# A change to a kernel

A Trainium2 kernel in raw Bass. Each change is traced through the code before it is run; then its result is given, and at the end why.

## The inputs

From the reference program:

~~~python
D_MODEL = 1024
BATCH = 1
SEQ = 256
DEPTH = 1
GRID_W = 64
CTX_LEN = 256
HEAD_DIM = 64
A_HEADS = 8
A_KV_HEADS = 2
A_GROUP = A_HEADS // A_KV_HEADS
A_WIDTH = A_HEADS * HEAD_DIM
B_HEADS = 4
B_V_DIM = 2 * HEAD_DIM
B_WIDTH = B_HEADS * B_V_DIM
N_BRANCH = 2
A_Q_COLS = A_HEADS * HEAD_DIM
A_KV_COLS = A_KV_HEADS * HEAD_DIM
B_QK_COLS = B_HEADS * 2 * HEAD_DIM
IN_SPLIT = [A_Q_COLS, A_KV_COLS, A_KV_COLS, B_QK_COLS, B_QK_COLS, B_WIDTH, D_MODEL, D_MODEL]
IN_COLS = sum(IN_SPLIT)
IN_OFFSETS = [int(v) for v in np.cumsum(IN_SPLIT)[:-1]]
ROPE_THETA = 10000.0
AXIS_PAIRS = HEAD_DIM // 4
Q_BLOCK = 128
N_EXPERTS = 32
TOP_K = 4
D_EXPERT = D_MODEL
SWIGLU_LIMIT = 7.0
SWIGLU_ALPHA = 1.702
MOE_BLOCK = 128
N_MOD = 6
EPS = 1e-6
SUBLN_EPS = 1e-5
DEPTH_2 = 2
N_MIXERS = 4
F32 = jnp.float32
OUT_SCALE = 0.5
A_HEADS_2 = 4
A_DQK = 128
A_DV = 256
A_CHUNK = 64
A_IN = 2 * A_HEADS_2 * A_DQK + 2 * A_HEADS_2 * A_DV + 2 * A_HEADS_2
B_HEADS_2 = 8
B_DH = 128
B_BLOCK = 256
def setup_inputs(seed=0):
    out = dict(first_inputs(seed))
    for name, value in second_inputs(seed + 1).items():
        if name != "x":
            out[name + "_2"] = value
    return out
def setup_inputs(seed=0):
    import zlib
    import numpy as np
    out = dict(_drawn_inputs(seed))
    spreads = {}
    factors = {'norm_attn': 4.703,
     'q_norm_a': 8.0,
     'k_norm_a': 8.0,
     'q_norm_b': 7.121,
     'k_norm_b': 7.069,
     'lambda_q1': 4.512,
     'lambda_q2': 8.0,
     'lambda_k2': 4.711,
     'subln_b': 4.081,
     'router_b': 4.101,
     'b_gate': 8.0,
     'b_up': 8.0,
     'b_down': 8.0,
     'norm_mix_2': 4.642,
     'norm_ffn_2': 5.021,
     'a_g_out_2': 8.0,
     'b_g_q_2': 8.0,
     'b_g_k_2': 8.0}
    for name, (base, spread) in spreads.items():
        noise = np.random.default_rng([zlib.crc32(name.encode()), seed]).standard_normal(out[name].shape)
        drawn = base * np.exp(spread * noise) if base else spread * noise
        out[name] = jnp.asarray(drawn.astype(out[name].dtype))
    for name, factor in factors.items():
        out[name] = (out[name] * factor).astype(out[name].dtype)
    return out
~~~

## The kernel

This version passes the check below. Parts that the changes do not touch are left out, as marked.

~~~python
from contextlib import ExitStack
import math
import numpy as np
import concourse.bass as bass
import concourse.mybir as mybir
F32 = mybir.dt.float32
I32 = mybir.dt.int32
ALU = mybir.AluOpType
ACT = mybir.ActivationFunctionType
AX = mybir.AxisListType.X
T = 256
D = 1024
KT = 8
NE = 32
EPS = 1e-6
NEG = -1e30
LAM_INIT = 0.8 - 0.6 * math.exp(0.0)
DFF = 2816
FK = DFF // 128
SLOT = 4096
NSLOT = 6
CAP = 64
LIMIT = CAP
ARENA = 21248
PCOL = {}
_at = 0
for _name, _n in (("norm_attn", 8), ("qna", 1), ("kna", 1), ("qnb", 1), ("knb", 1), ("subln", 1),
                  ("norm_mlp", 8), ("c2", 16), ("b_ada", 96), ("b_gate", 256), ("b_up", 256),
                  ("norm_mix", 16), ("norm_ffn", 16), ("a_g_out", 8), ("gq", 1), ("gk", 1),
                  ("lam", 4), ("bi", 1), ("bf", 1)):
    PCOL[_name] = _at
    _at += _n
NP = _at
CCOL = {}
_at = 0
for _name, _n in (("ident", 128), ("ones", 128), ("blk", 128), ("r1", 128), ("r2", 128), ("swp", 128),
                  ("cos1", 256), ("sin1", 256), ("mask0", 256), ("mask1", 256), ("inv", 1), ("iota", 128)):
    CCOL[_name] = _at
    _at += _n
NCC = _at
def shape_constants():
    c = np.zeros((128, NCC), np.float32)
    def put(name, a):
        c[:, CCOL[name]:CCOL[name] + a.shape[1]] = a
    i = np.arange(128)
    put("ident", np.eye(128, dtype=np.float32))
    put("ones", np.ones((128, 128), np.float32))
    put("blk", (i[:, None] // 64 == i[None, :] // 64).astype(np.float32))
    r = np.zeros((128, 128), np.float32)
    r[i[1::2], i[0::2]] = -1.0
    r[i[0::2], i[1::2]] = 1.0
    put("r1", r)
    r = np.zeros((128, 128), np.float32)
    r[i[16:32], i[0:16]] = -1.0
    r[i[0:16], i[16:32]] = 1.0
    put("r2", r)
    put("swp", ((i[:, None] + 64) % 128 == i[None, :]).astype(np.float32))
    n = np.arange(T)
    inv = (1.0 / (np.float32(10000.0) ** (np.arange(16, dtype=np.float32) / np.float32(16)))).astype(np.float32)
    ang = np.concatenate([(n // 64).astype(np.float32)[:, None] * inv,
                          (n % 64).astype(np.float32)[:, None] * inv], axis=1)
    pair = (i % 64) // 2
    put("cos1", np.cos(ang.astype(np.float64)).astype(np.float32).T[pair])
    put("sin1", np.sin(ang.astype(np.float64)).astype(np.float32).T[pair])
    for q in range(2):
        put(f"mask{q}", np.where(n[None, :] <= i[:, None] + 128 * q, 0.0, NEG).astype(np.float32))
    iv = np.zeros(128, np.float32)
    half = (np.float32(500000.0) ** (-np.arange(16, dtype=np.float32) * np.float32(2.0 / 32))).astype(np.float32)
    iv[0:16] = half
    iv[16:32] = half
    put("inv", iv[:, None])
    put("iota", np.tile(np.arange(128, dtype=np.float32) % CAP, (128, 1)))
    return c
class Queue:
    def __init__(self, sem):
        self.sem, self.n, self.items, self.met = sem, 0, [], {}
    def _waits(self, needs):
        top = {}
        def walk(x):
            if x is None:
                return
            if isinstance(x, list):
                for y in x:
                    walk(y)
                return
            k = id(x[0])
            if x[1] > self.met.get(k, 0) and x[1] > top.get(k, (None, 0))[1]:
                top[k] = x
# ... lines 89 to 93 left out
    def __call__(self, fn, *needs):
        self.n += 1
        self.items.append((self._waits(needs), fn, self.sem, 1))
        return (self.sem, self.n)
    def dma(self, fn, sem, count, *needs):
        self.items.append((self._waits(needs), fn, sem, 16))
        return (sem, count)
    def last(self):
        return (self.sem, self.n)
    def wait(self, *needs):
        self.items.append((self._waits(needs), None, None, 0))
    def replay(self, eng):
        self.play(eng, self.items)
# ... lines 107 to 121 left out
class Ring:
    def __init__(self, aps):
        self.aps, self.free = aps, [(k, []) for k in range(len(aps))]
    def take(self):
        assert self.free, "no buffer of the ring is free"
        k, readers = self.free.pop(0)
        return k, self.aps[k], readers
    def give(self, k, *readers):
        self.free.append((k, list(readers)))
def pipeline(gens, width):
    gens, active = list(gens), []
    while gens or active:
        if gens and len(active) < width:
            active.append(gens.pop(0))
        still = []
        for g in active:
            try:
                next(g)
                still.append(g)
            except StopIteration:
                pass
        active = still
def build(nc, A, stage=99):
    with ExitStack() as ctx:
        def sb(name, shape, dt=F32):
            return ctx.enter_context(nc.sbuf_tensor(name, shape, dt))
        def sem(name):
            return ctx.enter_context(nc.semaphore(name))
# ... lines 150 to 161 left out
        PS = [ctx.enter_context(nc.psum_tensor(f"ps{i}", [128, 512], F32)) for i in range(8)]
# ... lines 163 to 166 left out
        def C(name, w=128, p=128):
            return con[0:p, CCOL[name]:CCOL[name] + w]
        def P(name, j=0, w=1, p=128):
            return par[0:p, PCOL[name] + j:PCOL[name] + j + w]
        nld = [0]
        def load(dst, src):
            nld[0] += 16
            act.dma(lambda e: e.dma_start(dst, src), s_ld, nld[0])
        at = [0]
        def alloc(cols, p=128):
            a = arena[0:p, at[0]:at[0] + cols]
            at[0] += cols
            assert at[0] <= ARENA, at[0]
            return a
        def alloc3(k, n, p=128):
            return alloc(k * n, p).rearrange("p (k n) -> p k n", k=k)
        smat = [0]
        def tiny(cols, p=128):
            a = small[0:p, smat[0]:smat[0] + cols]
            smat[0] += cols
            assert smat[0] <= 640, smat[0]
            return a
        def phase():
            ends = [pe.last(), dve.last(), act.last(), pool.last()]
            for q in (pe, dve, act, pool):
                q.wait(ends)
            at[0] = 0
            smat[0] = 0
# ... lines 195 to 204 left out
        ld = (s_ld, nld[0])
        slot_n = [0] * NSLOT
        slots = Ring([ringt[:, i, :] for i in range(NSLOT)])
        class Slot:
            def __init__(self, key, src, k, n):
                self.key = key
                self.k, ap, free = slots.take()
                self.ap = ap[:, 0:k * n].rearrange("p (k n) -> p k n", k=k)
                slot_n[self.k] += 16
                dst = self.ap
                self.tok = sp.dma(lambda e: e.dma_start(dst, src), s_slot[self.k], slot_n[self.k], free)
            def done(self, *toks):
                slots.give(self.k, *toks)
        early = []
        def wcols(w, c0, n=512, k0=0, k=8, ahead=False):
            key = (w.tensor.name, w.offset, c0, n, k0, k)
            if early and not ahead:
                assert early[0].key == key, (early[0].key, key)
                return early.pop(0)
            slot = Slot(key, w.rearrange("(k p) n -> p k n", p=128)[:, k0:k0 + k, c0:c0 + n], k, n)
            if ahead:
                early.append(slot)
            return slot
        queues = [pe, dve, act, pool, sp]
        def fork(flag, t_flag, limit, within, beyond, extra):
# ... lines 230 to 254 left out
            return end
        bank = Ring([p[:, :] for p in PS])
        def mms(out, pairs, *needs):
            pairs = list(pairs)
            def go(e):
                for i, (l, r) in enumerate(pairs):
                    m = e.matmul(out, l, r, start=i == 0, stop=i == len(pairs) - 1, skip_group_check=True)
                return m
            return pe(go, *needs)
        def tt(q, out, a, b, op, *needs):
            return q(lambda e: e.tensor_tensor(out, a, b, op), *needs)
        def ts(q, out, a, s1, s2, op0, op1, *needs):
            if op1 is None:
                return q(lambda e: e.tensor_scalar(out, a, s1, None, op0), *needs)
            return q(lambda e: e.tensor_scalar(out, a, s1, s2, op0, op1), *needs)
        def stt(out, a, s, b, op0, op1, *needs, acc=None):
            if acc is None:
                return dve(lambda e: e.scalar_tensor_tensor(out, a, s, b, op0, op1), *needs)
            return dve(lambda e: e.scalar_tensor_tensor(out, a, s, b, op0, op1, accum_out=acc), *needs)
        def af(out, a, func, *needs, **kw):
            return act(lambda e: e.activation(out, a, func, **kw), *needs)
        def inv_rms(out, ss_ps, ss_tok, n, eps, free):
            a = ts(dve, out, ss_ps, 1.0 / n, eps, ALU.mult, ALU.add, ss_tok, free)
            b = af(out, out, ACT.Sqrt, a)
            c = dve(lambda e: e.reciprocal(out, out), b)
            return c, a
        def norm_full(src, src_tok, rs, sqb, free):
            s = af(sqb[:, :, :], src, ACT.Square, src_tok, free)
            b, ps, fr = bank.take()
            m = mms(ps[:, 0:T], [(C("ones"), sqb[:, k, :]) for k in range(KT)], s, ld, fr)
            t, used = inv_rms(rs, ps[:, 0:T], m, D, EPS, free)
            bank.give(b, used)
            return t
        hx = alloc3(KT, T)
        hc = ctxT
        sq = alloc3(KT, T)
        mod = sb("mod", [128, 96])
        sc2 = tiny(16)
        t_silu = af(sc2, P("c2", 0, 16), ACT.Silu, ld)
        c2 = sc2.rearrange("p (k t) -> p k t", t=2)
        mod_tok = []
        def ada():
            for s in range(12):
                w = wcols(A["w_ada"][0], 512 * s)
                b, ps, fr = bank.take()
                for j in range(4):
                    m = mms(ps[:, 2 * j:2 * j + 2], [(w.ap[:, k, 128 * j:128 * j + 128], c2[:, k, :]) for k in range(KT)],
                            w.tok, t_silu, fr)
                w.done(m)
                t = tt(dve, mod[:, 8 * s:8 * s + 8], ps[:, 0:8], P("b_ada", 8 * s, 8), ALU.add, m, ld)
                bank.give(b, t)
                mod_tok.append(t)
        ada()
        def M(part, k, who=0):
            j = 2 * (8 * part + k) + who
            return mod[:, j:j + 1]
        ga1 = tiny(16)
        gm1 = tiny(8)
        m3 = mod[:, :].rearrange("p (c k t) -> p c k t", c=6, t=2)
        for who in range(2):
            g = ga1.rearrange("p (t k) -> p t k", t=2)[:, who, :]
            t_g = stt(g, m3[:, 1, :, who], 1.0, P("norm_attn", 0, 8), ALU.add, ALU.mult, mod_tok[-1], ld)
        def modulated(src, dst, rs, t_rs, gcol, shcol, t_g, scr):
            for k in range(KT):
                n, buf, fr = scr.take()
                a = stt(buf[:, 0:T], src[:, k, :], gcol(k), rs, ALU.mult, ALU.mult, t_rs, t_g, fr)
                b = af(dst[:, k, :], buf[:, 0:T], ACT.Identity, a, bias=shcol(k))
                scr.give(n, b)
            return b
        scrA = [alloc(512) for _ in range(6)]
        scr = Ring(scrA)
        rsx = alloc(T)
        rsc = alloc(T)
        t_rsx = norm_full(xT[:, :, :], ld, rsx, sq, None)
        t_rsc = norm_full(ctxT[:, :, :], ld, rsc, sq, pe.last())
        t_hx = modulated(xT, hx, rsx, t_rsx, lambda k: ga1[:, k:k + 1], lambda k: M(0, k, 0), t_g, scr)
        t_hc = modulated(ctxT, hc, rsc, t_rsc, lambda k: ga1[:, 8 + k:9 + k], lambda k: M(0, k, 1), t_g, scr)
        lam = tiny(1)
        nlam = tiny(1)
        lamt = tiny(4)
        b, ps, fr = bank.take()
        t = tt(dve, lamt[0:64, 0:2], P("lam", 0, 2, 64), P("lam", 2, 2, 64), ALU.mult, ld)
        t = mms(ps[:, 0:2], [(C("ones")[0:64, :], lamt[0:64, 0:2])], t, ld, fr)
        t = af(lamt[:, 2:4], ps[:, 0:2], ACT.Exp, t)
        bank.give(b, t)
        t = tt(dve, lam, lamt[:, 3:4], lamt[:, 2:3], ALU.subtract, t)
        t_lam = ts(dve, nlam, lam, -LAM_INIT, None, ALU.add, None, t)
        def head_norm(ps, tok, b, n, gcol, blk, div, dst, rot=None, needs=None):
            ks, s, fs = scr.take()
            kq, q, fq = scr.take()
            t1 = af(s[:, 0:n], ps[:, 0:n], ACT.Square, tok, fs)
            b2, ps2, fr2 = bank.take()
            m = mms(ps2[:, 0:n], [(blk, s[:, 0:n])], t1, fr2)
            yield
            t2, used = inv_rms(s[:, n:2 * n] if n <= 256 else s[:, 0:n], ps2[:, 0:n], m, div, EPS, None)
            rs = s[:, n:2 * n] if n <= 256 else s[:, 0:n]
            bank.give(b2, used)
            if rot is None:
                t3 = stt(dst, ps[:, 0:n], gcol, rs, ALU.mult, ALU.mult, t2, needs)
                bank.give(b, t3)
                scr.give(ks, t3)
                scr.give(kq)
                yield t3
                return
            R, cs, sn, t_rot = rot
            t3 = stt(q[:, 0:n], ps[:, 0:n], gcol, rs, ALU.mult, ALU.mult, t2, fq)
            bank.give(b, t3)
            yield
# ... lines 363 to 379 left out
        T_ = {}
        def run(gen, key):
            for t in gen:
                if t is not None:
                    T_[key] = t
                yield
        def qk_chunk(w, col, rhs, t_rhs, gcol, dst, rot, key, last=False):
            b, ps, fr = bank.take()
            m = mms(ps[:, 0:T], [(w.ap[:, k, col:col + 128], rhs[:, k, :]) for k in range(KT)], w.tok, t_rhs, fr)
            if last:
                w.done(m)
            yield
            yield from run(head_norm(ps, m, b, T, gcol, C("blk"), 64, dst, rot), key)
        W_in = A["w_in"][0]
        w0 = wcols(W_in, 0)
        w1 = wcols(W_in, 512)
        def v_tok(w, c0, n, rhs_tiles, dst, key, done=None):
            for j, (h, tk, q) in enumerate(rhs_tiles):
                b, ps, fr = bank.take()
                m = mms(ps[:, 0:n], [(h[:, k, 128 * q:128 * q + 128], w.ap[:, k, c0:c0 + n]) for k in range(KT)], w.tok, tk, fr)
                T_[key, j] = af(dst(j), ps[:, 0:n], ACT.Copy, m)
                bank.give(b, T_[key, j])
            return m
        four = [(hx, t_hx, 0), (hx, t_hx, 1), (hc, t_hc, 0), (hc, t_hc, 1)]
        pipeline([qk_chunk(w0, 128 * c, hx, t_hx, P("qna"), qa[:, c, :], rot1, ("qa", c), c == 3) for c in range(4)], 2)
        pipeline([qk_chunk(w1, 0, hx, t_hx, P("kna"), kA[:, 0:T], rot1, ("ka", 0)),
                  qk_chunk(w1, 0, hc, t_hc, P("kna"), kA[:, T:2 * T], None, ("ka", 1)),
                  qk_chunk(w1, 256, hx, t_hx, P("qnb"), qb[:, 0, :], rot1, ("qb", 0)),
                  qk_chunk(w1, 384, hx, t_hx, P("qnb"), qb[:, 1, :], rot1, ("qb", 1))], 2)
        m = v_tok(w1, 128, 128, four, lambda j: va[:, j, :], "va")
        w1.done(m)
        b, ps, fr = bank.take()
        m = mms(ps, [(C("swp"), kA)], T_["ka", 0], T_["ka", 1], fr)
        T_["kS"] = af(kS, ps, ACT.Copy, m)
        bank.give(b, T_["kS"])
        w2 = wcols(W_in, 1024)
        w3 = wcols(W_in, 1536)
        w4 = wcols(W_in, 2048)
        gens = [qk_chunk(w2, 0, hx, t_hx, P("qnb"), qb[:, 2, :], rot1, ("qb", 2)),
                qk_chunk(w2, 128, hx, t_hx, P("qnb"), qb[:, 3, :], rot1, ("qb", 3))]
        for c in range(4):
            w, col = (w2, 256 + 128 * c) if c < 2 else (w3, 128 * (c - 2))
            gens.append(qk_chunk(w, col, hx, t_hx, P("knb"), kb[:, c, 0:T], rot1, ("kb", c, 0)))
            gens.append(qk_chunk(w, col, hc, t_hc, P("knb"), kb[:, c, T:2 * T], None, ("kb", c, 1), c == 1))
        pipeline(gens, 2)
        m = v_tok(w3, 256, 256, four, lambda j: vb[:, j, 0:256], "vb0")
        w3.done(m)
        m = v_tok(w4, 0, 256, four, lambda j: vb[:, j, 256:512], "vb1")
        m_w4 = m
        yaT = alloc3(4, T)
        ybT = alloc3(4, T)
        PT = Ring([alloc3(4, T), sq[:, 0:4, :]])
        smcol = sb("smcol", [128, 256])
        smn = [0]
        def smc():
            smn[0] = (smn[0] + 1) % 64
            return smcol[:, 4 * smn[0]:4 * smn[0] + 4]
        def softmax(qap, kap, n, scale, tq, mask=None):
            b, ps, fr = bank.take()
            m = mms(ps[:, 0:n], [(qap, kap)], tq, fr)
            yield
            st = smc()
            src = ps[:, 0:n]
            kp, p, fp = scr.take()
            if mask is not None:
                m = tt(dve, p[:, 0:n], ps[:, 0:n], mask, ALU.add, m, fp)
                bank.give(b, m)
                src = p[:, 0:n]
            t = dve(lambda e: e.tensor_reduce(st[:, 0:1], src, AX, ALU.max), m)
            t = ts(dve, st[:, 1:2], st[:, 0:1], -scale, None, ALU.mult, None, t)
            t = af(p[:, 0:n], src, ACT.Exp, t, fp, bias=st[:, 1:2], scale=scale, accum_out=st[:, 2:3])
            if mask is None:
                bank.give(b, t)
            yield
            t = dve(lambda e: e.reciprocal(st[:, 3:4], st[:, 2:3]), t)
            yield (kp, p, st, t)
        def turn(p, tp, n, pt, qt, ftok):
            b, ps, fr = bank.take()
            def go(e):
                for j in range(n // 128):
                    mm = e.transpose(ps[:, 128 * j:128 * j + 128], p[:, 128 * j:128 * j + 128], C("ident"))
                return mm
            m = pe(go, tp, fr, ld)
            src = ps[:, 0:n].rearrange("p (j q) -> p j q", q=128)
            t = af(pt[:, 0:n // 128, 128 * qt:128 * qt + 128], src, ACT.Copy, m, ftok)
            bank.give(b, t)
            return m, t
        def last_of(gen):
            r = None
            for r in gen:
                if r is None:
                    yield
            return r
        def head_a(h):
            g, half = h // 4, 64 * (h % 2)
            K, tk = (kA, [T_["ka", 0], T_["ka", 1]]) if g == h % 2 else (kS, T_["kS"])
            kpt, pt, fpt = PT.take()
            ev = []
            for qt in range(2):
                kp, p, st, t = yield from last_of(softmax(
                    qa[half:half + 64, h // 2, 128 * qt:128 * qt + 128], K[half:half + 64, :], 512, 0.125,
                    [tk, T_["qa", h // 2]]))
                t = ts(dve, p, p, st[:, 3:4], None, ALU.mult, None, t)
                yield
                m, e = turn(p, t, 512, pt, qt, fpt)
                scr.give(kp, m)
                ev.append(e)
            yield
            b, ps, fr = bank.take()
            m = mms(ps[half:half + 64, 0:T], [(va[:, j, 64 * g:64 * g + 64], pt[:, j, :]) for j in range(4)],
                    ev, [T_["va", j] for j in range(4)], fr)
            PT.give(kpt, m)
            T_["ya", h] = af(yaT[half:half + 64, h // 2, :], ps[half:half + 64, 0:T], ACT.Copy, m)
            bank.give(b, T_["ya", h])
            yield
        pipeline([head_a(h) for h in range(8)], 2)
        def head_b(h):
            kpt, pt, fpt = PT.take()
            ev = []
            for qt in range(2):
                r = []
                for mm in range(2):
                    half = 64 * mm
                    r.append((yield from last_of(softmax(
                        qb[half:half + 64, h, 128 * qt:128 * qt + 128], kb[half:half + 64, h, :], 512, 0.125,
                        [T_["qb", h], T_["kb", h, 0], T_["kb", h, 1]]))))
                (k0, p0, s0, t0), (k1, p1, s1, t1) = r
                t = tt(dve, s1[:, 3:4], s1[:, 3:4], nlam, ALU.mult, t1, t_lam)
                t = ts(dve, p1, p1, s1[:, 3:4], None, ALU.mult, None, t)
                t = stt(p0, p0, s0[:, 3:4], p1, ALU.mult, ALU.add, t, t0)
                scr.give(k1, t)
                yield
                m, e = turn(p0, t, 512, pt, qt, fpt)
                scr.give(k0, m)
                ev.append(e)
            yield
            b, ps, fr = bank.take()
            m = mms(ps[:, 0:T], [(vb[:, j, 128 * h:128 * h + 128], pt[:, j, :]) for j in range(4)],
                    ev, [T_["vb0", j] for j in range(4)], [T_["vb1", j] for j in range(4)], fr)
            PT.give(kpt, m)
            ks, s, fs = scr.take()
            t = af(s[:, 0:T], ps[:, 0:T], ACT.Square, m, fs)
            b2, ps2, fr2 = bank.take()
            m = mms(ps2[:, 0:T], [(C("ones"), s[:, 0:T])], t, fr2)
            yield
            t, used = inv_rms(s[:, T:2 * T], ps2[:, 0:T], m, 128, 1e-5, None)
            bank.give(b2, used)
            t = stt(s[:, 0:T], ps[:, 0:T], P("subln"), s[:, T:2 * T], ALU.mult, ALU.mult, t)
            bank.give(b, t)
            T_["yb", h] = ts(dve, ybT[:, h, :], s[:, 0:T], 1.0 - LAM_INIT, None, ALU.mult, None, t)
            scr.give(ks, T_["yb", h])
            yield
        pipeline([head_b(h) for h in range(4)], 2)
        att = [pe.last(), dve.last(), act.last()]
        sga = ctxT
        sgb = kb.rearrange("p k n -> p (k n)").rearrange("p (k n) -> p k n", k=8)
        w5 = wcols(W_in, 2560)
        w6 = wcols(W_in, 3072)
        w7 = wcols(W_in, 3584)
        w8 = wcols(W_in, 4096, 256)
        gcols = [(w4, 256), (w4, 384)] + [(w, 128 * j) for w in (w5, w6, w7) for j in range(4)] + [(w8, 0), (w8, 128)]
        for i, (w, col) in enumerate(gcols):
            b, ps, fr = bank.take()
            m = mms(ps[:, 0:T], [(w.ap[:, k, col:col + 128], hx[:, k, :]) for k in range(KT)], w.tok, fr, m_w4)
            if i in (1, 5, 9, 13, 15):
                w.done(m)
            dst = (sga if i < 8 else sgb)[:, i % 8, :]
            t = af(dst, ps[:, 0:T], ACT.Sigmoid, m, att)
            bank.give(b, t)
            T_["g", i] = t
        mg = sq
        for half in range(2):
            wa = wcols(A["w_oa"][0], 512 * half, 512, 0, 4)
            wb = wcols(A["w_ob"][0], 512 * half, 512, 0, 4)
            for j in range(4):
                c = 4 * half + j
                b, ps, fr = bank.take()
                m1 = mms(ps[:, 0:T], [(wa.ap[:, k, 128 * j:128 * j + 128], yaT[:, k, :]) for k in range(4)],
                         wa.tok, [T_["ya", h] for h in range(8)], fr)
                m2 = mms(ps[:, T:2 * T], [(wb.ap[:, k, 128 * j:128 * j + 128], ybT[:, k, :]) for k in range(4)],
                         wb.tok, [T_["yb", h] for h in range(4)])
                t1 = tt(dve, mg[:, c, :], ps[:, 0:T], sga[:, c, :], ALU.mult, m2, T_["g", c])
                kt_, u, fu = scr.take()
                t2 = tt(dve, u[:, 0:T], ps[:, T:2 * T], sgb[:, c, :], ALU.mult, m2, T_["g", 8 + c], fu)
                bank.give(b, t2)
                t3 = tt(dve, mg[:, c, :], mg[:, c, :], u[:, 0:T], ALU.add, t1, t2)
                scr.give(kt_, t3)
            wa.done(m1)
            wb.done(m2)
        def project_out(w_, K, src, t_src, gate, split=8):
            for half in range(2):
                ws = [wcols(w_, 512 * half, 512, k0, min(8, K - k0)) for k0 in range(0, K, 8)]
                for j in range(4):
                    c = 4 * half + j
                    b, ps, fr = bank.take()
                    prs = [(ws[k // 8].ap[:, k % 8, 128 * j:128 * j + 128], src[:, k, :]) for k in range(K)]
                    m = mms(ps[:, 0:T], prs, [w.tok for w in ws], t_src, fr)
                    if gate is None:
                        t = tt(dve, xT[:, c, :], ps[:, 0:T], xT[:, c, :], ALU.add, m)
                    else:
                        t = stt(xT[:, c, :], ps[:, 0:T], gate(c), xT[:, c, :], ALU.mult, ALU.add, m)
                    bank.give(b, t)
                for w in ws:
                    w.done(m)
            return t
        t_x = project_out(A["w_out"][0], KT, mg, t3, lambda c: M(2, c))
        def moe(t_x, following):
            phase()
            h2 = alloc3(KT, T)
            sq = alloc3(KT, T)
            scr = Ring([alloc(512) for _ in range(4)])
            rs = alloc(T)
            wT = alloc(T, NE)
            gm1 = tiny(8)
            t_g = stt(gm1, m3[:, 4, :, 0], 1.0, P("norm_mlp", 0, 8), ALU.add, ALU.mult)
            t_rs = norm_full(xT[:, :, :], t_x, rs, sq, None)
            t_h = modulated(xT, h2, rs, t_rs, lambda k: gm1[:, k:k + 1], lambda k: M(3, k), t_g, scr)
            tw, tm, Gs = [], [], []
            mT = alloc(T, NE)
            for q in range(2):
                b, ps, fr = bank.take()
                m = mms(ps[:, 0:NE], [(h2[:, k, 128 * q:128 * q + 128], rw[:, k, :]) for k in range(KT)], t_h, fr)
                L, E_, G, Q, R_ = (tiny(NE) for _ in range(5))
                m8, s = tiny(8), tiny(4)
                t = tt(dve, L, ps[:, 0:NE], rb[:, :], ALU.add, m)
                bank.give(b, t)
                t = dve(lambda e, m8=m8, L=L: e.max(m8, L), t)
                t0 = ts(dve, s[:, 0:1], m8[:, 0:1], -1.0, None, ALU.mult, None, t)
                te = af(E_, L, ACT.Exp, t0, bias=s[:, 0:1])
                t1 = dve(lambda e, G=G, L=L, m8=m8, s=s: e.tensor_scalar(
                    G, L, m8[:, 3:4], 0.0, ALU.is_gt, ALU.add, accum_out=s[:, 1:2]), t)
                t2 = ts(dve, Q, L, m8[:, 3:4], None, ALU.is_equal, None, t)
                t3 = dve(lambda e, R_=R_, Q=Q: e.tensor_tensor_scan(R_, Q, Q, 0.0, ALU.add, ALU.bypass), t2)
                t4 = ts(dve, R_, R_, s[:, 1:2], 4.0, ALU.add, ALU.is_le, t3, t1)
                t5 = tt(dve, Q, Q, R_, ALU.mult, t4)
                t6 = tt(dve, G, G, Q, ALU.add, t5)
                Wt = E_
                t7 = stt(Wt, G, 1.0, E_, ALU.mult, ALU.mult, t6, te, acc=s[:, 2:3])
# ... lines 618 to 654 left out
            Y = [PS[4 + c // 2][:, T * (c % 2):T * (c % 2) + T] for c in range(8)]
# ... lines 656 to 661 left out
            for q in range(2):
                for g in range(2):
                    b, ps, fr = bank.take()
                    def go(e, ps=ps, q=q, g=g):
                        for j in range(4):
                            m = e.transpose(ps[:, 128 * j:128 * j + 128],
                                            h2[:, 4 * g + j, 128 * q:128 * q + 128], C("ident"))
                        return m
                    m = pe(go, t_h, fr)
                    t_tok = af(htok[:, q, 512 * g:512 * g + 512], ps, ACT.Copy, m)
                    bank.give(b, t_tok)
            mark = at[0]
            def finish(m):
                for c in range(8):
                    stt(xT[:, c, :], Y[c], M(5, c), xT[:, c, :], ALU.mult, ALU.add, m)
                for args in following:
                    wcols(*args, ahead=True)
            def swiglu(out, ps, gsl, usl, ex, f, m, s, fs, scale_by, free):
                n = gsl.stop - gsl.start
                g, u = s[:, 0:n], s[:, T:T + n]
                t1 = ts(dve, g, ps[:, gsl], P("b_gate", 8 * ex + f), 7.0, ALU.add, ALU.min, m, fs)
                t2 = ts(dve, u, ps[:, usl], P("b_up", 8 * ex + f), 7.0, ALU.add, ALU.min, m, fs)
                t3 = af(out, g, ACT.Sigmoid, t1, free, scale=1.702)
                t4 = ts(dve, u, u, -7.0, 1.0, ALU.max, ALU.add, t2)
                if scale_by is not None:
                    t4 = tt(dve, u, u, scale_by[0], ALU.mult, t4, scale_by[1])
                t5 = tt(dve, g, g, u, ALU.mult, t4, t3)
                return tt(dve, out, out, g, ALU.mult, t5), t2
            def routed():
                at[0] = mark
                xgs = Ring([alloc3(KT, CAP) for _ in range(2)])
                aTs = Ring([alloc3(KT, CAP) for _ in range(2)])
                ygs = Ring([alloc(512) for _ in range(2)])
                PwTs = Ring([alloc(T) for _ in range(2)])
                Ss = Ring([alloc(6 * CAP) for _ in range(2)])
                guss = Ring([alloc3(3, D, CAP) for _ in range(2)])
                def gather(ex):
                    kS_, S, fS = Ss.take()
                    kx, xg, fx = xgs.take()
                    kp, PwT, fp = PwTs.take()
                    for q in range(2):
                        t1 = ts(dve, S[:, CAP * q:CAP * q + CAP], C("iota", CAP), posK[:, q, ex:ex + 1], None,
                                ALU.is_equal, None, t_pos, fS)
                    for q in range(2):
                        t2 = ts(dve, S[:, 2 * CAP * (q + 1):2 * CAP * (q + 2)], C("iota"), posK[:, q, ex:ex + 1],
                                Gs[q][0][:, ex:ex + 1], ALU.is_equal, ALU.mult, t_pos, fS)
                    b, ps, fr = bank.take()
                    def go(e):
                        for j in range(KT):
                            for q in range(2):
                                m = e.matmul(ps[:, CAP * j:CAP * j + CAP], htok[:, q, 128 * j:128 * j + 128],
                                             S[:, CAP * q:CAP * q + CAP], start=q == 0, stop=q == 1,
                                             skip_group_check=True)
                        return m
                    m = pe(go, t1, t_tok, fr)
                    t = af(xg[:, :, :], ps.rearrange("p (j s) -> p j s", j=KT), ACT.Copy, m, fx)
                    bank.give(b, t)
                    b2, ps2, fr2 = bank.take()
                    def go2(e):
                        for q in range(2):
                            m = e.transpose(ps2[:, 128 * q:128 * q + 128], S[:, 2 * CAP * (q + 1):2 * CAP * (q + 2)],
                                            C("ident"))
                        return m
                    m = pe(go2, t2, fr2)
                    tp = af(PwT, ps2[:, 0:T], ACT.Copy, m, fp)
                    bank.give(b2, tp)
                    Ss.give(kS_, m)
                    return kx, xg, t, kp, PwT, tp
                def gate_up(ex, xg, t_xg):
                    two = [bank.take() for _ in range(2)]
                    sel = C("ident")[:, ex:ex + 1].to_broadcast([128, CAP])
                    def bias(e):
                        for h in range(2):
                            for r in range(2):
                                m = e.matmul(two[h][1][CAP * r:CAP * r + CAP, :], sel, brow[:, r, 512 * h:512 * h + 512],
                                             start=True, stop=False, skip_group_check=True)
                        return m
                    pe(bias, t_br, [x[2] for x in two])
                    for kh in range(2):
                        w = [wcols(W[ex], 0, 1024, 4 * kh, 4) for W in (Wg, Wu)]
                        def go(e, w=w, kh=kh):
                            for k in range(4):
                                for h in range(2):
                                    for r in range(2):
                                        m = e.matmul(two[h][1][CAP * r:CAP * r + CAP, :], xg[:, 4 * kh + k, :],
                                                     w[r].ap[:, k, 512 * h:512 * h + 512], start=False,
                                                     stop=kh == 1 and k == 3, skip_group_check=True)
                            return m
                        m = pe(go, [x.tok for x in w], t_xg)
                        for x in w:
                            x.done(m)
                    return two, m
                def act_of(two, m):
                    kg, gus, fg = guss.take()
                    out = []
                    for h in range(2):
                        sl = slice(512 * h, 512 * h + 512)
                        g, u, sg = gus[:, 0, sl], gus[:, 1, sl], gus[:, 2, sl]
                        ps = two[h][1]
                        t1 = ts(dve, g, ps[0:CAP, :], 7.0, None, ALU.min, None, m, fg)
                        t2 = ts(dve, u, ps[CAP:2 * CAP, :], 7.0, -7.0, ALU.min, ALU.max, m, fg)
                        bank.give(two[h][0], t1, t2)
                        t3 = af(sg, g, ACT.Sigmoid, t1, fg, scale=1.702)
                        t4 = stt(u, u, 1.0, g, ALU.add, ALU.mult, t2, t1)
                        out.append(tt(dve, u, u, sg, ALU.mult, t4, t3))
                    return kg, gus, out
                def down(ex, kg, gus, t_act):
                    kaT, aT, fa = aTs.take()
                    b, ps, fr = bank.take()
                    def turn_act(e, h):
                        for j in range(4 * h, 4 * h + 4):
                            m = e.transpose(ps[:, CAP * j:CAP * j + CAP], gus[:, 1, 128 * j:128 * j + 128],
                                            C("ident", CAP, CAP))
                        return m
                    m0 = pe(lambda e: turn_act(e, 0), t_act[0], fr)
                    m1 = pe(lambda e: turn_act(e, 1), t_act[1])
                    guss.give(kg, m1)
                    t = af(aT[:, :, :], ps.rearrange("p (j s) -> p j s", j=KT), ACT.Copy, m1, fa)
                    bank.give(b, t)
                    b, ps2, fr = bank.take()
                    for kh in range(2):
                        wd = wcols(Wd[ex], 0, 1024, 4 * kh, 4)
                        def go(e, wd=wd, kh=kh):
                            for k in range(4):
                                for h in range(2):
                                    m = e.matmul(ps2[CAP * h:CAP * h + CAP, :], aT[:, 4 * kh + k, :],
                                                 wd.ap[:, k, 512 * h:512 * h + 512], start=kh == 0 and k == 0,
                                                 stop=kh == 1 and k == 3, skip_group_check=True)
                            return m
                        m = pe(go, wd.tok, t, fr)
                        wd.done(m)
                    aTs.give(kaT, m)
                    ky, yg, fy = ygs.take()
                    t = af(yg, ps2, ACT.Copy, m, fy)
                    bank.give(b, t)
                    return ky, yg, t
                def put_back(ex, ky, yg, t_yg, kp, PwT, t_pw):
                    def go(e):
                        for c in range(4):
                            for h in range(2):
                                m = e.matmul(Y[4 * h + c], yg[CAP * h:CAP * h + CAP, 128 * c:128 * c + 128],
                                             PwT[CAP * h:CAP * h + CAP, :], start=False, stop=ex == NE - 1,
                                             skip_group_check=True)
                        return m
                    m = pe(go, t_yg, t_pw)
                    ygs.give(ky, m)
                    PwTs.give(kp, m)
                    return m
                nxt = gather(0)
                owed = None
                for ex in range(NE):
                    kx, xg, t_xg, kp, PwT, t_pw = nxt
                    two, m = gate_up(ex, xg, t_xg)
                    xgs.give(kx, m)
                    kg, gus, t_act = act_of(two, m)
                    if owed is not None:
                        put_back(*owed)
                    if ex + 1 < NE:
                        nxt = gather(ex + 1)
                    ky, yg, t_yg = down(ex, kg, gus, t_act)
                    owed = (ex, ky, yg, t_yg, kp, PwT, t_pw)
                finish(put_back(*owed))
            def dense():
                at[0] = mark
                acts = Ring([alloc3(KT, T)])
                wb = Ring([alloc(T), alloc(T)])
                for ex in range(NE):
                    ka, ac, fa = acts.take()
                    b, bt, fb = bank.take()
                    m = mms(bt[:, 0:T], [(C("ident")[0:NE, ex:ex + 1].to_broadcast([NE, 128]), wT)], tw, fb)
                    kw, wbt, fw = wb.take()
                    t_wb = af(wbt, bt[:, 0:T], ACT.Copy, m, fw)
                    bank.give(b, t_wb)
                    toks = []
                    w = [wcols(W[ex], 0, 1024, k0, 4) for W, k0 in order[0:4]]
                    for f in range(8):
                        b, ps, fr = bank.take()
                        for r in range(2):
                            m = mms(ps[:, T * r:T * r + T], [(w[2 * (k // 4) + r].ap[:, k % 4, 128 * f:128 * f + 128],
                                                              h2[:, k, :]) for k in range(KT)], [x.tok for x in w], fr)
                        ks, s, fs = scr.take()
                        t, used = swiglu(ac[:, f, :], ps, slice(0, T), slice(T, 2 * T), ex, f, m, s, fs, (wbt, t_wb), fa)
                        bank.give(b, used)
                        scr.give(ks, t)
                        toks.append(t)
                    for x in w:
                        x.done(m)
                    wb.give(kw, t)
                    for kh in range(2):
                        wd = wcols(Wd[ex], 0, 1024, 4 * kh, 4)
                        def go(e, wd=wd, kh=kh, ac=ac, last=ex == NE - 1):
                            for k in range(4):
                                for c in range(8):
                                    m = e.matmul(Y[c], wd.ap[:, k, 128 * c:128 * c + 128], ac[:, 4 * kh + k, :],
                                                 start=False, stop=last and kh == 1 and k == 3, skip_group_check=True)
                            return m
# ... lines 858 to 862 left out
        if stage >= 2:
            Wa = A["a_w_in"][0]
            t_x = moe(t_x, [(Wa, 512 * i) for i in range(6)] if stage >= 3 else [])
        def normed(t_x, gname, layer):
            u = alloc3(KT, T)
            sq = alloc3(KT, T)
            rs = alloc(T)
            t_rs = norm_full(xT[:, :, :], t_x, rs, sq, None)
            for k in range(KT):
                t = stt(u[:, k, :], xT[:, k, :], P(gname, 8 * layer + k), rs, ALU.mult, ALU.mult, t_rs)
            return u, t, sq
        def ffn(t_x, layer):
# ... lines 875 to 877 left out
            W = A["ffn_w_in"][layer]
# ... lines 879 to 893 left out
        def mlstm(t_x):
# ... lines 895 to 904 left out
            W = A["a_w_in"][0]
# ... lines 906 to 1013 left out
        def moba(t_x):
# ... lines 1015 to 1023 left out
            PT = Ring([alloc3(2, T), alloc3(2, T)])
# ... lines 1025 to 1027 left out
            MAGIC = 12582912.0
# ... lines 1029 to 1042 left out
            W = A["b_w_in"][0]
            def chunk(w, col, gcol, dst, key, last):
                b, ps, fr = bank.take()
                m = mms(ps[:, 0:T], [(w.ap[:, k, col:col + 128], u[:, k, :]) for k in range(KT)], w.tok, t_u, fr)
                if last:
                    w.done(m)
                yield
                yield from run(head_norm(ps, m, b, T, gcol, C("ones"), 128, dst, rot2), key)
# ... lines 1051 to 1103 left out
STAGE = 99
_DIRECT = ["b_down", "b_gate", "b_up", "router_w", "router_b", "w_ada", "w_in", "w_oa", "w_ob", "w_out", "w_gate", "w_up", "w_down"]
_SECOND = {"a_w_in": "a_w_in_2", "a_w_out": "a_w_out_2", "b_w_in": "b_w_in_2", "b_w_out": "b_w_out_2",
           "ffn_w_in": "ffn_w_in_2", "ffn_w_out": "ffn_w_out_2", "positions": "positions_2"}
def kernel(**inputs):
# ... lines 1109 to 1112 left out
    I = {k: _np.asarray(v) for k, v in inputs.items()}
    par = _np.zeros((128, NP), _np.float32)
    def put(name, a):
        par[0:a.shape[0], PCOL[name]:PCOL[name] + a.shape[1]] = a
    def cols(v):
        return _np.ascontiguousarray(v.reshape(-1, 128).T)
    def twice(v):
        return _np.concatenate([v, v])[:, None]
# ... lines 1121 to 1146 left out
    A = {n: nc.dram_tensor(f"in_{n}", a.shape, _mybir.dt.from_np(a.dtype), kind="ExternalInput").ap()
         for n, a in arrays.items()}
    A["out"] = nc.dram_tensor("out_0", (D, T), F32, kind="ExternalOutput").ap()
# ... lines 1150 to 1153 left out
~~~

## The check

Each version is built for the chip and then run in the instruction-level simulator with its race detector on. The run must end, and the outputs must be finite and agree with the reference within bounds. A version can fail by a data race, a semaphore race, a deadlock, NaN or inf, wrong values, a read of memory that it has not written, or a refusal by the build. The simulator fills memory that was never written with NaN and refuses most reads of bytes that still belong to an earlier tile.

## Change 1, to the kernel above

~~~diff
--- before.py
+++ after.py
@@ -34,7 +34,7 @@
 CCOL = {}
 _at = 0
 for _name, _n in (("ident", 128), ("ones", 128), ("blk", 128), ("r1", 128), ("r2", 128), ("swp", 128),
-                  ("cos1", 256), ("sin1", 256), ("mask0", 256), ("mask1", 256), ("inv", 1), ("iota", 128)):
+                  ("cos1", 256), ("sin1", 256), ("mask0", 256), ("mask1", 256), ("inv", 1), ("iota", 128), ("sel2", 2)):
     CCOL[_name] = _at
     _at += _n
 NCC = _at
@@ -69,6 +69,7 @@
     iv[0:16] = half
     iv[16:32] = half
     put("inv", iv[:, None])
+    put("sel2", (i[:, None] % 32 == np.arange(2)[None, :]).astype(np.float32))
     put("iota", np.tile(np.arange(128, dtype=np.float32) % CAP, (128, 1)))
     return c
 class Queue:
@@ -289,22 +290,40 @@
         hc = ctxT
         sq = alloc3(KT, T)
         mod = sb("mod", [128, 96])
-        sc2 = tiny(16)
-        t_silu = af(sc2, P("c2", 0, 16), ACT.Silu, ld)
-        c2 = sc2.rearrange("p (k t) -> p k t", t=2)
+        c32 = alloc3(KT, 32)
+        t_c0 = pool(lambda e: e.memset(c32, 0.0))
+        t_silu = af(c32[:, :, 0:2], P("c2", 0, 16).rearrange("p (k t) -> p k t", t=2), ACT.Silu, ld, t_c0)
         mod_tok = []
-        def ada():
-            for s in range(12):
-                w = wcols(A["w_ada"][0], 512 * s)
-                b, ps, fr = bank.take()
+        scr = Ring([alloc(512) for _ in range(6)])
+        def ada(s):
+            w = wcols(A["w_ada"][0], 512 * s)
+            b, ps, fr = bank.take()
+            def go(e):
+                for r in range(2):
+                    for g in range(4):
+                        m = e.matmul(ps[32 * g:32 * g + 32, :], c32[:, g + 4 * r, :], w.ap[:, g + 4 * r, :],
+                                     start=r == 0, stop=r == 1, skip_group_check=True)
+                return m
+            m = pe(go, w.tok, t_silu, fr)
+            w.done(m)
+            yield
+            kr, rows, fr = scr.take()
+            t = af(rows, ps, ACT.Copy, m, fr)
+            bank.give(b, t)
+            yield
+            b, ps, fr = bank.take()
+            def go2(e):
                 for j in range(4):
-                    m = mms(ps[:, 2 * j:2 * j + 2], [(w.ap[:, k, 128 * j:128 * j + 128], c2[:, k, :]) for k in range(KT)],
-                            w.tok, t_silu, fr)
-                w.done(m)
-                t = tt(dve, mod[:, 8 * s:8 * s + 8], ps[:, 0:8], P("b_ada", 8 * s, 8), ALU.add, m, ld)
-                bank.give(b, t)
-                mod_tok.append(t)
-        ada()
+                    m = e.matmul(ps[:, 2 * j:2 * j + 2], rows[:, 128 * j:128 * j + 128], C("sel2", 2),
+                                 start=True, stop=True, skip_group_check=True)
+                return m
+            m = pe(go2, t, fr)
+            scr.give(kr, m)
+            t = tt(dve, mod[:, 8 * s:8 * s + 8], ps[:, 0:8], P("b_ada", 8 * s, 8), ALU.add, m, ld)
+            bank.give(b, t)
+            mod_tok.append(t)
+            yield
+        pipeline([ada(s) for s in range(4)], 3)
         def M(part, k, who=0):
             j = 2 * (8 * part + k) + who
             return mod[:, j:j + 1]
@@ -321,8 +340,6 @@
                 b = af(dst[:, k, :], buf[:, 0:T], ACT.Identity, a, bias=shcol(k))
                 scr.give(n, b)
             return b
-        scrA = [alloc(512) for _ in range(6)]
-        scr = Ring(scrA)
         rsx = alloc(T)
         rsc = alloc(T)
         t_rsx = norm_full(xT[:, :, :], ld, rsx, sq, None)
@@ -428,7 +445,7 @@
         m_w4 = m
         yaT = alloc3(4, T)
         ybT = alloc3(4, T)
-        PT = Ring([alloc3(4, T), sq[:, 0:4, :]])
+        PT = Ring([alloc3(4, T), sq[:, 0:4, :], sq[:, 4:8, :]])
         smcol = sb("smcol", [128, 256])
         smn = [0]
         def smc():
@@ -492,7 +509,7 @@
             T_["ya", h] = af(yaT[half:half + 64, h // 2, :], ps[half:half + 64, 0:T], ACT.Copy, m)
             bank.give(b, T_["ya", h])
             yield
-        pipeline([head_a(h) for h in range(8)], 2)
+        pipeline([g for h in range(8) for g in ([head_a(h)] + ([ada(4 + h // 2)] if h % 2 == 0 else []))], 3)
         def head_b(h):
             kpt, pt, fpt = PT.take()
             ev = []
@@ -529,7 +546,7 @@
             T_["yb", h] = ts(dve, ybT[:, h, :], s[:, 0:T], 1.0 - LAM_INIT, None, ALU.mult, None, t)
             scr.give(ks, T_["yb", h])
             yield
-        pipeline([head_b(h) for h in range(4)], 2)
+        pipeline([g for h in range(4) for g in (head_b(h), ada(8 + h))], 3)
         att = [pe.last(), dve.last(), act.last()]
         sga = ctxT
         sgb = kb.rearrange("p k n -> p (k n)").rearrange("p (k n) -> p k n", k=8)
@@ -582,7 +599,7 @@
                 for w in ws:
                     w.done(m)
             return t
-        t_x = project_out(A["w_out"][0], KT, mg, t3, lambda c: M(2, c))
+        t_x = project_out(A["w_out"][0], KT, mg, [t3] + mod_tok, lambda c: M(2, c))
         def moe(t_x, following):
             phase()
             h2 = alloc3(KT, T)
@@ -695,16 +712,18 @@
                 PwTs = Ring([alloc(T) for _ in range(2)])
                 Ss = Ring([alloc(6 * CAP) for _ in range(2)])
                 guss = Ring([alloc3(3, D, CAP) for _ in range(2)])
-                def gather(ex):
+                def select(ex):
                     kS_, S, fS = Ss.take()
-                    kx, xg, fx = xgs.take()
-                    kp, PwT, fp = PwTs.take()
                     for q in range(2):
                         t1 = ts(dve, S[:, CAP * q:CAP * q + CAP], C("iota", CAP), posK[:, q, ex:ex + 1], None,
                                 ALU.is_equal, None, t_pos, fS)
                     for q in range(2):
                         t2 = ts(dve, S[:, 2 * CAP * (q + 1):2 * CAP * (q + 2)], C("iota"), posK[:, q, ex:ex + 1],
                                 Gs[q][0][:, ex:ex + 1], ALU.is_equal, ALU.mult, t_pos, fS)
+                    return kS_, S, t1, t2
+                def gather(kS_, S, t1, t2):
+                    kx, xg, fx = xgs.take()
+                    kp, PwT, fp = PwTs.take()
                     b, ps, fr = bank.take()
                     def go(e):
                         for j in range(KT):
@@ -807,17 +826,19 @@
                     ygs.give(ky, m)
                     PwTs.give(kp, m)
                     return m
-                nxt = gather(0)
+                nxt = gather(*select(0))
                 owed = None
                 for ex in range(NE):
                     kx, xg, t_xg, kp, PwT, t_pw = nxt
+                    if ex + 1 < NE:
+                        sel = select(ex + 1)
                     two, m = gate_up(ex, xg, t_xg)
                     xgs.give(kx, m)
                     kg, gus, t_act = act_of(two, m)
                     if owed is not None:
                         put_back(*owed)
                     if ex + 1 < NE:
-                        nxt = gather(ex + 1)
+                        nxt = gather(*sel)
                     ky, yg, t_yg = down(ex, kg, gus, t_act)
                     owed = (ex, ky, yg, t_yg, kp, PwT, t_pw)
                 finish(put_back(*owed))
~~~

### Trace

1. Hunks in the diff's order.
- `CCOL` gains `sel2` (2 columns after `iota`), and `shape_constants` fills it.
- `ada` becomes a generator. `c32` is 8x32 arena columns, zeroed by pool and filled by Silu. `scr` is created earlier. Each `ada(s)` takes a weight slot, a bank, a `scr` buffer, then a second bank. Four calls run in `pipeline(..., 3)`.
- The old `scrA` block goes, and `PT` gains a third entry `sq[:, 4:8, :]`.
- `ada(4..7)` joins the `head_a` pipeline and `ada(8..11)` the `head_b` pipeline, both at width 3.
- `project_out` waits on `[t3] + mod_tok`.
- `gather` splits into `select` and `gather`, and the loop calls `select(ex + 1)` before `gate_up`.

2. `sel2`. Column t has ones at partitions 32g+t. Only `go2` reads it, with no `ld` among its needs. Is the load ordered? `go` waits on `t_silu`, and that activation waits on `ld`, the total count of `s_ld`. PE is therefore past the load before `go2`. `con` is sized and loaded in lines left out, so nothing is claimed there. The order closes.

3. `c32`. The pool memset writes all 256 columns. ACT writes `c32[:, :, 0:2]` after `t_c0`. PE waits on `t_silu`, so the memset is covered through ACT. Columns 2..31 are zeros, so output rows 32g+2 to 32g+31 should be zeros.

4. Arithmetic of `go` as intended. For g=0..3 with r=0, then g=0..3 with r=1, stationary [128,32] and moving [128,512] give [32,512], one full bank of one quadrant. The Trainium skill's PSUM page says that the start flag clears a bank over the quadrants written, so the four groups do not clear one another. Row 32g+t then holds k=g plus k=g+4. Contracting with `sel2` gives all eight k at `[128, 2]`. The formula is right and the operands are legal.

5. Which bank does `go` really address? The body is
 `b, ps, fr = bank.take()` / `def go(e): ... e.matmul(ps[32 * g:32 * g + 32, :], ...)` / `m = pe(go, ...)`,
 then two yields, then again `b, ps, fr = bank.take()` and `def go2(e)`.
 `Queue.__call__` does not call the function. It runs `self.items.append((self._waits(needs), fn, self.sem, 1))`, and `replay` plays the items later. `go` names the local `ps` as a free variable with no default argument. By replay, that variable holds the second bank. Elsewhere a loop binds it explicitly: `def go(e, ps=ps, q=q, g=g)`, and `gather` and `down` use a second name `ps2`. In `ada` nothing freezes it.

6. What does the copy address? `t = af(rows, ps, ACT.Copy, m, fr)` passes `ps` as an argument of `af`, and the lambda there closes over `af`'s own parameter `a`. That value is the first bank, taken before the rebinding. Writer and reader therefore part ways.

7. First trips of `pipeline([ada(s) for s in range(4)], 3)` by hand, with free list 0..7.
- Round 1: `ada(0)` takes bank 0 and records `go`.
- Round 2: `ada(0)` records the copy from PS[0] and gives bank 0. `ada(1)` takes bank 1.
- Round 3: `ada(0)` takes bank 2, rebinding `ps`. `ada(1)` records its copy from PS[1]. `ada(2)` takes bank 3.
- Round 4: `ada(1)` takes bank 4, and `ada(2)` copies from PS[3].
- Round 5: `ada(2)` takes bank 5, and `ada(3)` takes bank 6.
- Round 6: `ada(3)` copies from PS[6]. Round 7: it takes bank 7.
 At replay the eight matmuls of `ada(0)` go to PS[2], those of `ada(1)` to PS[4], of `ada(2)` to PS[5], of `ada(3)` to PS[7]. The ACT copies read PS[0], PS[1], PS[3] and PS[6].

8. Has anything written PS[0] before the first copy? In the printed code `ada` is the first user of `bank`, and the `norm_full` calls come later. Lines 163 to 166 after the `PS` allocation are left out, and a clearing there cannot be ruled out. From what is printed, the first ACT copy waits on `m`, which really is complete, and reads [128, 512] of PS[0] that no instruction has written. This is a read of unwritten memory, and its contents are NaN. If it went on, `rows` would be NaN, then `mod`, and everything after it.

9. Could a race be met before that? Before this copy PE has only the matmuls into PS[2] from `ada(0)`, and possibly those into PS[4] from `ada(1)`. No engine reads those banks yet. The later `go2` of `ada(0)` writes PS[2] on the same queue, in order. In the attention pipelines the misplaced `go` can land in a bank whose owner is another head at that time, since its waits carry the first bank's `fr`. That is a possible conflict, but far later.

10. `w` and `rows`. `w` is assigned once per call, so `w.ap` is right. `rows` is also assigned once, and `go2` sees the final `ps`, its own bank. Only `go` is misbound.

11. Modulation order. Four steps fill `mod` columns 0..31. `ga1` needs part 1, columns 16..31, and `M(0, ...)` columns 0..15, so `mod_tok[-1]` after s=3 suffices. `M(2, c)` needs columns 32..47 and waits on all of `mod_tok`. Parts 3 to 5 are read after `phase()`.

12. Ring capacities. `scr` has 6 buffers. Three `head_b` hold at most 2 each, and two `head_b` with one `ada` hold 5. `PT` has 3 entries for at most three heads. `sq[:, 4:8, :]` was last read by PE in `norm_full`, and the copy in `turn` waits on a later PE transpose. Weight slots: `w2` and `w3` are released, `w4` stays held, and each `ada` releases its slot in the step that takes it.

13. `select`. Its t1 and t2 come back unchanged, and its `Ss` buffer waits on `fS`. Before `select(ex + 1)`, `gather` has given the earlier buffer back, so both of the two buffers are free. `sel` in the loop and `sel` in `gate_up` are different locals. No fault there.

14. Space: the arena gains 256 columns. With the printed shapes the first phase stays well below 21248, and the hidden allocations are not counted.

15. Weighing. The late binding of `ps` in `ada` is certain on every schedule and strikes in the first instructions of the kernel. The misplaced writes later in attention come second. The forecast is a failure on the first ACT copy from PS[0], as a read of never-written PSUM. The NaN it carries is the same event seen further on.

Verdict before the run: it reads memory that it has not written, or goes out of bounds (chance of passing: 3 in 100).

### Result

The version read memory that it had not written, or went out of bounds.

~~~text
RuntimeError: Attempt to read data for psum tensor ps0 (id: 1) accessed memory that's uninitialized
~~~

## Trying a fix

Step 5 found it: in `ada`, `go` is played after `ps` has been rebound. Tensor `ps0` in the message is the first bank of `ada(0)`, which the ACT copy reads and the late-bound matmuls never write. Binding `ps` where `go` is defined restores the match; `go2` already uses its own bank.

~~~diff
--- before.py
+++ after.py
@@ -299,5 +299,5 @@
             w = wcols(A["w_ada"][0], 512 * s)
             b, ps, fr = bank.take()
-            def go(e):
+            def go(e, ps=ps):
                 for r in range(2):
                     for g in range(4):
~~~

The eight matmuls now fill all four quadrants of the bank that their `fr` guards and that the copy reads, so `rows` is fully written and `sel2` sums it. No space, count or wait changes, and every ring assertion was already met while the queues were recorded. The remaining risk is a fault hidden until now, chiefly buffer ordering in the attention pipelines at width 3, where `head_norm` returned `kq` without its readers. A pass is more likely. Chance of passing: 83 in 100.

The patched version passed the check.

The run confirms the cure: with `ps=ps`, `go` fills the bank that the copy reads, and the values agree with the reference; the patched version was not run on a chip. It adds no wait and gives up no part of the change. No order fault from `scr.give(kq)`, which the forecast feared, was reported. `head_norm` does not run in the attention pipelines of width 3: in the printed code before them it runs in the `qk_chunk` pipelines of width 2, and only the ring entry that it gives back reaches the attention heads. `go2` needs no such binding, and `gather` and `down` use `ps2`. No hunk was tested alone.

## Why change 1 failed

The rule comes from the code and Python's late binding: a deferred closure sees a local's last value, while an operand handed to a helper is fixed at the call. In the passing kernel the old `ada` went through `mms`, whose `go` closes over its own parameter `out`. A chip would be harmed too: the copy would take whatever the bank held (the Trainium skill's PSUM page says 0.0 in a fresh process, otherwise leftovers).

The trace in hindsight. The forecast was right. Step 5 decided it by asking what `ps` is when `go` is played, and step 6 showed that the copy keeps the first bank. The recount of step 7 holds: writes go to banks 2, 4, 5, 7 and copies read banks 0, 1, 3, 6. Step 8 left open whether left-out lines clear the bank; the message settles that they had not made it readable. The later conflict in the attention pipelines, step 9, was never reached; it springs from the same misbinding, so the patched version does not have it.

To carry over. When a change inlines a deferred instruction function, in a generator or elsewhere, check every free variable it names for a rebinding before replay, and compare it with operands that helpers such as `af` or `mms` captured as parameters.
